# A change to a kernel

A Trainium2 kernel in raw Bass. Each change is traced through the code before it is run; then its result is given, and at the end why.

## The inputs

From the reference program:

~~~python
D_MODEL = 1024
BATCH = 1
SEQ = 1024
DEPTH = 1
DEC_BATCH = 8
DEC_SEQ = 16
PAST_LEN = 512
CHUNK = 64
HEAD_DIM = 64
N_HEADS = D_MODEL // HEAD_DIM
H_B = (5 * N_HEADS) // 16
H_C = (5 * N_HEADS) // 16
H_A = N_HEADS - H_B - H_C
D_MIX = N_HEADS * HEAD_DIM
D_IN = 3 * D_MIX + H_A
BAND_CHUNKS = 8
BAND = BAND_CHUNKS * CHUNK
REL_CLIP = 128
N_REL = 2 * REL_CLIP + 1
Q_BLOCK = 128
N_GROUPS = 4
EXPERTS_PER_GROUP = 4
N_EXPERTS = N_GROUPS * EXPERTS_PER_GROUP
TOP_K = 2
D_EXPERT = D_MODEL // 4
D_PLE = 256
FORGET_BIAS = 2.0
EPS = 1e-6
ATTN_SCALE = HEAD_DIM ** -0.5
NEG_INF = -1e30
kernel_name = 'streaming_hybrid_fox_band_stickbreak_hmoe'
~~~

The reference program's inputs, by name, type and shape:

~~~text
x_prompt: float32 [1, 1024, 1024]
x_sample: float32 [8, 16, 1024]
p_prompt: float32 [1, 1, 1024, 256]
p_sample: float32 [1, 8, 16, 256]
cache_a_k: float32 [1, 8, 512, 6, 64]
cache_a_v: float32 [1, 8, 512, 6, 64]
cache_a_logf: float32 [1, 8, 512, 6]
cache_b_k: float32 [1, 8, 512, 5, 64]
cache_b_v: float32 [1, 8, 512, 5, 64]
cache_c_k: float32 [1, 8, 512, 5, 64]
cache_c_v: float32 [1, 8, 512, 5, 64]
norm_mix: float32 [1, 1024]
w_in: float32 [1, 1024, 3078]
b_f: float32 [1, 6]
g_qa: float32 [1, 64]
g_ka: float32 [1, 64]
g_qb: float32 [1, 64]
g_kb: float32 [1, 64]
rel_bias: float32 [1, 5, 257]
g_mix_out: float32 [1, 1024]
w_out: float32 [1, 1024, 1024]
norm_ffn: float32 [1, 1024]
w_router_group: float32 [1, 1024, 4]
b_router_group: float32 [1, 4]
w_router_expert: float32 [1, 1024, 16]
b_router_expert: float32 [1, 16]
w_exp_gate: float32 [1, 16, 1024, 256]
w_exp_up: float32 [1, 16, 1024, 256]
w_exp_down: float32 [1, 16, 256, 1024]
w_ple: float32 [1, 256, 1024]
norm_ple: float32 [1, 1024]
w_ple_gate: float32 [1, 1024, 1024]
~~~

## The kernel

This version passes the check below. Parts that the changes do not touch are left out, as marked.

~~~python
from contextlib import ExitStack
import concourse.bass as bass
from concourse import mybir
F32 = mybir.dt.float32
F32R = mybir.dt.float32r
BF16 = mybir.dt.bfloat16
ACT = mybir.ActivationFunctionType
ALU = mybir.AluOpType
AX = mybir.AxisListType
ds = bass.ds
P = 128
D = 1024
KD = D // P
SEQ = 1024
NB, TS = 8, 16
PAST = 512
TOK = SEQ + NB * TS
NT = TOK // P
QT = SEQ // P
H, HD = 16, 64
HA, HB, HC = 6, 5, 5
# ... lines 22 to 24 left out
EXT = 768
PT = PAST // P
NE, NG, EG, DE = 16, 4, 4, 256
DP = 256
ROWS = 104
BS = 2 * ROWS
BLOCKS = (2 * TOK - NE) // BS + NE
PAIRS = (BLOCKS + 1) // 2
# ... lines 33 to 39 stand in the diff
SCALE = HD ** -0.5
def wait(e, sem, count, own=None):
# ... lines 42 to 44 left out
    if own is not None and not isinstance(count, int):
        e.sem_inc(own, 1)
class Steps:
    def __init__(self, e, sem, base, own=None):
        self.e, self.sem, self.base, self.n, self.own = e, sem, base, 0, own
    def then(self, ins):
        self.n += 1
        ins.then_inc(self.sem, 1)
        wait(self.e, self.sem, self.base + self.n, self.own)
# ... lines 54 to 83 left out
def fill_matrices(pool, c, s):
# ... lines 85 to 88 left out
        s.then(pool.affine_select(out=v, in_=v, compare_op=op, fill=fill, base=base,
                                  pattern=pattern, channel_multiplier=mult))
# ... lines 91 to 104 left out
    rows = c["block_rows"]
# ... lines 106 to 118 left out
def causal_scores(pe, c, score, qT, kT, q):
    two = range(2)
# ... lines 121 to 123 left out
    for lo in range(0, P * (q + 1), 512):
        hi = min(lo + 512, P * (q + 1))
        for e in two:
            rows = slice(HD * e, HD * e + HD)
# ... lines 128 to 130 left out
def projection(nc, c, a, dram, h, early):
    with ExitStack() as ctx:
        sb = lambda n, s, d=F32: ctx.enter_context(nc.sbuf_tensor(n, s, d))
        ps = lambda n, s: ctx.enter_context(nc.psum_tensor(n, s, F32))
        used = []
        def sem(n):
            used.append(ctx.enter_context(nc.semaphore(n)))
            return used[-1]
        two = range(2)
# ... lines 140 to 145 left out
        ZS, XS, QS = 4, 3, 4
# ... lines 147 to 153 left out
        late = h[:, 4:4 + XS, :].rearrange("p g n -> p (g n)")
        stage = [late[:, SEQ * u:SEQ * u + SEQ].rearrange("p (k n) -> p k n", k=KD) for u in range(XS)]
        biasx = late[0:HB, 0:EXT]
        cp = late[0:HA, 0:2 * SEQ].rearrange("h (i n) -> h i n", i=2)
# ... lines 158 to 177 left out
        tp = score[:, 0, :].rearrange("p (u n) -> p u n", u=2)
# ... lines 179 to 239 left out
        with nc.Block() as block:
# ... lines 241 to 409 left out
            def _(act):
# ... lines 411 to 420 left out
                def rows(n):
# ... lines 422 to 495 left out
            def _(dve):
# ... lines 497 to 515 left out
                def scale_heads(U):
# ... lines 517 to 527 left out
                    for i, (lo, hi) in enumerate(((0, na), (na, nh))):
                        if lo < hi:
                            part = row[:, HD * lo:HD * hi].rearrange("p (h d) -> p h d", d=HD)
                            ins = dve.tensor_tensor(part, part, gk[:, i, :].unsqueeze(1).to_broadcast([P, hi - lo, HD]), ALU.mult)
# ... lines 532 to 634 left out
    for half in range(2):
# ... lines 636 to 639 left out
def sample_values(pe, out, pt_new, pt_past, v, cv):
    both = v[:, QT, :].unsqueeze(1).to_broadcast([P, 2, HD])
    pe.matmul(out.rearrange("p (e d) -> p e d", d=HD), pt_new, both, start=True, stop=False, skip_group_check=True)
    for kt in range(PT):
        for j in range(NB // 2):
            rows = slice(2 * TS * j, 2 * TS * j + 2 * TS)
# ... lines 646 to 655 left out
def norm_heads(dve, row, sm, gmo, m2):
    for g, (h0, nh) in enumerate(GROUPS):
        cols = slice(HD * h0, HD * (h0 + nh))
        ins = dve.scalar_tensor_tensor(out=m2[:, cols], in0=row[:, cols], scalar=sm[:, g:g + 1], in1=gmo[:, cols],
                                       op0=ALU.mult, op1=ALU.mult)
    return ins
def heads(nc, c, a, dram, merged, released, early, late, mixw):
    name = "heads_"
    with ExitStack() as ctx:
        sb = lambda n, s, d=F32: ctx.enter_context(nc.sbuf_tensor(name + n, s, d))
        ps = lambda n, s: ctx.enter_context(nc.psum_tensor(name + n, s, F32))
        def sem(n):
            released.append(ctx.enter_context(nc.semaphore(name + n)))
            return released[-1]
        two = range(2)
# ... lines 671 to 683 left out
        spare = lambda i, n: early["ring"][:, NT * 2 * HD + P * i:NT * 2 * HD + P * (i + n)]
# ... lines 685 to 691 left out
        tp = ps("turn", [P, 2, 512])
# ... lines 693 to 698 left out
        for g, (h0, nh) in enumerate(pairs):
            if nh == 2:
                tiles = [(q, q) for q in ([0, 7, 3, 6, 2, 5, 1, 4] if band(g) else [7, 6, 5, 4, 0, 3, 1, 2] if forget(g) else [7, 0, 6, 1, 5, 2, 4, 3])]
            else:
                tiles = [(7, 0), (6, 1), (5, 2), (4, 3)]
# ... lines 704 to 758 left out
        with nc.Block() as block:
            @block.sync
            def _(sp):
                def load_tokens(g):
# ... lines 763 to 769 left out
                    else:
                        for t, src in ((qT, j), (kT, KD + j)):
                            for e in two:
                                rows = dram["qkT"][src, HD * (h0 % 2):HD * (h0 % 2) + HD, :]
# ... lines 774 to 776 left out
                    for e in range(nh):
                        if forget(g):
                            load_forget_bias(sp, dram, h0 + e, bias[u][:, e, :], bias_loaded[u])
                        elif band(g):
                            at = P * EXT * (h0 + e - HA)
                            rows = bass.AP(dram["bias"].tensor, at + P - 1, [[EXT - 1, P], [1, PAST + P]])
# ... lines 783 to 832 left out
            def _(pe):
                ident, identb = c["ident"], c["identb"]
                def scores(U):
# ... lines 836 to 846 left out
                    rows = lambda e: slice(HD * e, HD * e + HD)
# ... lines 848 to 852 left out
                    if not prompt(U):
# ... lines 854 to 859 left out
                        for e in parts(U):
                            for j in range(NB // 2):
                                some = slice(2 * TS * j, 2 * TS * j + 2 * TS)
# ... lines 863 to 869 left out
                    for i in two:
                        for e in parts(U):
                            some = keys(U, e)[4 * i:4 * i + 4]
# ... lines 873 to 894 left out
                def values(U):
# ... lines 896 to 903 left out
                    at = {b: x for x, b in enumerate(blocks[U])}
# ... lines 905 to 989 left out
            def _(dve):
# ... lines 991 to 1034 left out
                def write(U):
# ... lines 1036 to 1056 left out
                    rows = op[:, s, P:2 * P].rearrange("p (e d) -> p e d", d=HD)
# ... lines 1058 to 1064 left out
                    elif soft(U):
                        ins = dve.tensor_tensor(out(q[0]), rows, by.unsqueeze(2).to_broadcast([P, nh, HD]), ALU.mult)
# ... lines 1067 to 1069 left out
                for x in range(NU + 2):
# ... lines 1071 to 1089 left out
                    if x == NU - 2:
                        dve.wait_ge(mixw["gmo_loaded"], 16)
                        dve.wait_ge(mixw["m_scale"], 1)
                        norm_heads(dve, merged[:, 0, :], mixw["sm"][:, 0, :], mixw["gmo"], mixw["m2"]).then_inc(mixw["m_normed"], 1)
# ... lines 1094 to 1097 left out
def over_tile_steps(e, step):
# ... lines 1099 to 1102 left out
        step(2 * m + 1, 1, m)
    step(NT - 1, 0, NT // 2)
# ... lines 1105 to 1111 stand in the diff
        sem = lambda n: ctx.enter_context(nc.semaphore("mix_" + n))
        two = range(2)
        w_out, w_low, w_r, b_r, gmo, gff, gcol = (mixw[n] for n in ("w_out", "w_low", "w_r", "b_r", "gmo", "gff", "gcol"))
# ... lines 1115 to 1121 left out
        mT = [mixw["mT"]] + [pair_mT[n % 2][:, :, :] for n in range(1, NT)]
        mT_low = [mixw["mT_low"]] + [pair_low[n % 2][:, :, :] for n in range(1, NT)]
        hT = sb("hT", [P, KD, P])
# ... lines 1125 to 1131 stand in the diff
        x_loaded = [sem(f"x_loaded{u}") for u in two]
        act_chain, m_scale, m_normed, m_turned = (mixw[n] for n in ("act_chain", "m_scale", "m_normed", "m_turned"))
# ... lines 1134 to 1153 left out
        with nc.Block() as block:
            @block.sync
            def _(sp):
# ... lines 1157 to 1162 left out
                sp.dma_start(g_ple[:, :], a["norm_ple_cols"]).then_inc(gate_loaded, 16)
                for n in range(NT):
                    if n + 2 < NT:
                        load(n + 2)
# ... lines 1167 to 1172 stand in the diff
            def _(pe):
                def turn(src, dst, ready, copied, n, done):
# ... lines 1175 to 1231 left out
            def _(act):
                def scale_heads(n):
                    wait(act, m_normed, n - 1)
                    group_scale(act, c, merged[:, n, :], sq, sm[:, n % 2, :], act_chain, 6 * n)
                    act.sem_inc(m_scale, 1)
# ... lines 1237 to 1276 left out
            def _(dve):
# ... lines 1278 to 1281 left out
                def norm_rows(n):
                    dve.wait_ge(h_scale, n + 1)
                    wait(dve, x_stored[n % 2], 16 * (n // 2))
# ... lines 1285 to 1315 left out
                def lower(n, halves=two):
                    for half in halves:
# ... lines 1318 to 1320 left out
                        lo = mT_low[n][:, 4 * half:4 * half + 4, :].rearrange("p j n -> p (j n)")
                        dve.tensor_tensor(lo, tm[:, half, :], hi.bitcast(F32), ALU.subtract).then_inc(m_lowered, 1)
# ... lines 1323 to 1341 left out
            def _(pool):
# ... lines 1343 to 1347 left out
                pool.iota(counts_i["lane"][:, :], pattern=[[0, 1]], base=0, channel_multiplier=1).then_inc(iotas, 1)
# ... lines 1349 to 1358 left out
                pool.memset(zeros[:, :], 0.0).then_inc(zero_made, 1)
                pool.wait_ge(zero_made, 1)
                spread = zeros[:, :].unsqueeze(1).to_broadcast([ROWS, 4, D // 4])
                for j in range(4 * LEAST_PAIRS, 4 * PAIRS):
                    pool.dma_start(dram["grouped"][j * ROWS:(j + 1) * ROWS, :].rearrange("p (i n) -> p i n", i=4), spread)\
                        .then_inc(zeroed, 16)
# ... lines 1365 to 1371 stand in the diff
        sem = lambda n: ctx.enter_context(nc.semaphore("moe_" + n))
        two = range(2)
        U32 = mybir.dt.uint32
        LATE = NT - EARLY_PLE
        SB2 = 2 * SLOTBLOCKS
        FT = DE // P
# ... lines 1378 to 1383 stand in the diff
        spare = lambda lo, n: taken[:, lo:lo + n]
        t16, M1, M2 = (spare(NT * NE * i, NT * NE).rearrange("p (n g e) -> p n g e", n=NT, g=NG) for i in range(3))
        M, pos = (spare(NT * NE * i, NT * NE).rearrange("p (n e) -> p n e", n=NT) for i in (3, 4))
        cmp = spare(NT * NE * 5, NT * NE).rearrange("p (e n) -> p e n", e=NE)
        M12 = spare(NT * NE, 2 * NT * NE).rearrange("p (k n e) -> p k n e", k=2, n=NT)
# ... lines 1389 to 1391 left out
        before = sb("before", [P, NE + 1])
        first_two = sb("first_two", [P, 2, NE])
        owner_two = sb("owner_two", [P, 2])
        bown = sb("bown", [P, SLOTBLOCKS])
        half_ = sb("half", [P, 1])
        slotf, part = (sb(n, [P, 2, NT]) for n in ("slotf", "part"))
        part_i = sb("part_i", [P, 2, NT], mybir.dt.int32)
        part_b, row_b = (sb(n, [P, 2, NT], BF16) for n in ("part_b", "row_b"))
# ... lines 1400 to 1419 stand in the diff
        turned_x = sb("xT", [P, 2 * KD * BS])
        xT = [turned_x[:, KD * BS * u:KD * BS * u + KD * BS].rearrange("p (k n) -> p k n", k=KD) for u in two]
        half_words = lambda lo, n: turned_x[:, lo:lo + n // 2].bitcast(BF16)
        at_row = half_words(0, 2 * NT * ROWS).rearrange("p (k n r) -> p k n r", k=2, n=NT)
        at_part = half_words(NT * ROWS, 2 * NT * SB2).rearrange("p (k n b) -> p k n b", k=2, n=NT)
# ... lines 1425 to 1430 stand in the diff
        hid_high, hid_low = (sb(n, [P, FT * BS], F32R) for n in ("hid_high", "hid_low"))
# ... lines 1432 to 1438 stand in the diff
        hT_low = [hT_both[:, 2 * D + D * u:3 * D + D * u].rearrange("p (k n) -> p k n", k=KD) for u in two]
        wg_high = [sb(f"wg_high{i}", [P, KD, 512], F32R) for i in two]
        ssq = sb("ssq", [P, NT])
        rstd = sb("rstd", [P, NT])
# ... lines 1443 to 1449 stand in the diff
        chosen = sem("chosen")
        counted = sem("counted")
        owned = sem("owned")
        two_owned = sem("two_owned")
# ... lines 1454 to 1459 stand in the diff
        split_high = sem("split_high")
# ... lines 1461 to 1477 left out
        y_stored = sem("y_stored")
# ... lines 1479 to 1485 stand in the diff
        late_loaded = [sem(f"late_loaded{i}") for i in range(LATE)]
        pled_half = sem("pled_half")
        ple_copied = sem("ple_copied")
# ... lines 1489 to 1524 left out
        with nc.Block() as block:
            @block.sync
            def _(sp):
                def step(b, u, m, last):
                    if last != "past":
                        e = sp.value_load(owner[0:1, ds(b, 1)], min_val=0, max_val=NE - 1)
                        if isinstance(b, int) and b == 1:
                            sp.wait_ge(x_loaded, 32)
                            sp.wait_ge(late_pled, 2 * LATE)
# ... lines 1534 to 1536 left out
                        if isinstance(b, int) and b == 1:
                            for i in range(LATE):
                                sp.wait_ge(late_copied, 2 * i + 2)
                                sp.dma_start(dram["ple"][P * i:P * i + P, :], late_pq[i]).then_inc(late_stored, 16)
                    if last == "past":
                        wait(sp, upped, b - 1, own)
                        sp.dma_start(wp, a["w_ple"].rearrange("(k p) n -> p k n", p=P)).then_inc(wp_loaded, 16)
                        sp.dma_start(pT, a["pT"][0:EARLY_PLE].rearrange("i p k n -> p i k n")).then_inc(p_loaded, 16)
                    if not (isinstance(b, int) and b < 2):
                        wait(sp, y_taken, YC * (b - 1), own)
                        sp.dma_start(block_rows(b - 2), y).then_inc(y_stored, 16)
                    if last == "past":
# ... lines 1549 to 1567 stand in the diff
                    sp.dma_start(a["y"][(NT - 1) * P:NT * P, 512 * half:512 * half + 512],
                                 yo[:, (NT - 1) % 2, 512 * half:512 * half + 512]).then_inc(out_stored[(NT - 1) % 2], 16)
# ... lines 1570 to 1572 left out
            def _(pool):
                def gather(b, u):
                    second = isinstance(b, int) and b == 1
                    if isinstance(b, int) and b == 2:
                        pool.wait_ge(turned, TG)
# ... lines 1578 to 1584 stand in the diff
                        rows_of = lambda t: index[:, u, t:t + 1]
                    for t in two:
                        pool.indirect_dma_start(out=(xg_second if second else xg)[:, t, :], out_offset=None, in_=dram["x_rows"],
                                                in_offset=bass.IndirectOffsetOnAxis(ap=rows_of(t), axis=0))\
                            .then_inc(x_second_loaded if second else x_loaded, 16)
                def step(b, u, m, last):
# ... lines 1591 to 1596 left out
                    if isinstance(b, int) and b == 1:
                        pool.wait_ge(late_stored, 16 * LATE)
                    pool.dma_start(wd[u], a["w_ed"][ds(e, 1)].rearrange("a (f p) n -> p (a f) n", p=P))\
# ... lines 1600 to 1606 stand in the diff
                wait(pool, y_stored, 32 * pairs + 16, pool_turns)
                def gather_rows(n):
# ... lines 1609 to 1613 left out
                def scale(n):
# ... lines 1615 to 1617 left out
                    pool.tensor_tensor(rstd[:, n:n + 1], rstd[:, n:n + 1], counts["root"][:, :], ALU.pow).then_inc(scaled, 1)
# ... lines 1619 to 1625 left out
            def _(pe):
# ... lines 1627 to 1677 left out
                        up(u, 1, 0)
                        up(u, 1, 1).then_inc(upped, 1)
# ... lines 1680 to 1686 stand in the diff
                    pe.wait_ge(p_loaded, 16)
                    for half in halves:
                        if n == 0 and half == 1:
                            pe.wait_ge(y_taken, 2 * YC * pairs)
                        wait(pe, ple_copied, 2 * n + half - 1)
# ... lines 1692 to 1705 left out
                def gate(n, half):
# ... lines 1707 to 1710 left out
                    for k in range(KD):
                        for i, (xs, ws) in enumerate(((hT, wg), (hT_low, wg_high), (hT, wg_high))):
                            mm = pe.matmul(gu[:, u, half, :], xs[u][:, k, :], ws[half][:, k, :],
                                           start=(k == 0 and i == 0), stop=(k == KD - 1 and i == 2))
                    if half == 1:
# ... lines 1716 to 1743 stand in the diff
                pe.wait_ge(wp_loaded, 16)
                pe.wait_ge(y_taken, 2 * YC * pairs - 1)
                for n in range(EARLY_PLE - 1):
                    ple(n)
# ... lines 1748 to 1757 left out
            def _(act):
                def copies(b, u):
                    for g in range(TG):
                        act.wait_ge(turned, TG * b + g + 1)
                        wait(act, upped, b - 1)
                        act.activation(xT[u][:, 2 * g:2 * g + 2, :].rearrange("p j n -> p (j n)"), tp[:, g % 2, 0:2 * BS],
                                       ACT.Copy).then_inc(copied, 1)
                def step(b, u, m, last):
                    if behind(b):
# ... lines 1767 to 1769 left out
                        act.activation(sig[:, :], gu[:, uu, 0, 0:FT * BS], ACT.Sigmoid).then_inc(opened, 1)
# ... lines 1771 to 1773 left out
                        act.activation(last_high if last == "past" else hid_high[:, :], sig[:, :], ACT.Copy).then_inc(raised, 1)
                    if last is None:
                        copies(b + 1, 1 - u)
                    if last != "past":
                        act.wait_ge(down_loaded[u], 16 * (m + 1))
                        wait(act, downed, YC * (b - 1))
                        act.activation(wd_high[u], wd[u], ACT.Copy).then_inc(down_split, 1)
# ... lines 1781 to 1787 stand in the diff
                        wait(act, gated, n - 1)
                        act.activation(hT[n % 2][:, 4 * half:4 * half + 4, :].rearrange("p j n -> p (j n)"), tp[:, half, :],
                                       ACT.Copy).then_inc(h_copied, 1)
# ... lines 1791 to 1800 left out
                def open_last():
                    n = NT - 1
                    act.wait_ge(scaled, n + 1)
                    wait(act, finished, n - 1)
                    for half in two:
# ... lines 1806 to 1811 stand in the diff
                for i in two:
# ... lines 1813 to 1828 stand in the diff
                    copy_ple(n)
                copy_ple(EARLY_PLE - 1, (0,))
                copy_rows(0)
                copy_ple(EARLY_PLE - 1, (1,))
# ... lines 1833 to 1840 left out
            def _(dve):
# ... lines 1842 to 1848 left out
                def take(b, to):
                    if to is y:
                        wait(dve, y_stored, 16 * b)
                    for t in two:
                        for half in two:
                            dve.wait_ge(downed, YC * b + 2 * t + half + 1)
                            dve.tensor_copy(to[:, t, 512 * half:512 * half + 512], yp[0:ROWS, half, :]).then_inc(y_taken, 1)
                def step(b, u, m, last):
                    if not behind(b):
                        split()
                    else:
# ... lines 1860 to 1863 left out
                        dve.tensor_tensor(sig[:, :], sig[:, :], gu[:, uu, 1, 0:FT * BS], ALU.mult).then_inc(multiplied, 1)
# ... lines 1865 to 1873 left out
                    if last != "past":
                        dve.wait_ge(down_split, b + 1)
                        dve.tensor_tensor(wd_low[u], wd[u], wd_high[u].bitcast(F32), ALU.subtract).then_inc(down_lowered, 1)
                def add_first():
# ... lines 1878 to 1882 left out
                    for half, signal in ((0, half_added), (1, added)):
                        some = slice(512 * half, 512 * half + 512)
                        dve.scalar_tensor_tensor(out=h[:, 0, some], in0=rows[0][:, 1, some], scalar=gates[:, 1, 0:1],
                                                 in1=h[:, 0, some], op0=ALU.mult, op1=ALU.add).then_inc(signal, 1)
# ... lines 1887 to 1893 left out
                def lower(n):
                    for half in two:
# ... lines 1896 to 1898 left out
                        lo = hT_low[n % 2][:, 4 * half:4 * half + 4, :].rearrange("p j n -> p (j n)")
                        dve.tensor_tensor(lo, tp[:, half, :], hi.bitcast(F32), ALU.subtract).then_inc(h_lowered, 1)
                def finish(n):
                    u = n % 2
                    s = Steps(dve, finish_chain, n)
                    if n < EARLY_PLE:
                        dve.wait_ge(ple_copied, 2 * n + 2)
                    else:
# ... lines 1907 to 1913 stand in the diff
                    u = n % 2
                    s = Steps(dve, finish_chain, n)
                    dve.wait_ge(late_loaded[n - EARLY_PLE], 16)
                    wait(dve, out_stored[u], 16 * (n // 2))
# ... lines 1918 to 1924 stand in the diff
                bc = lambda x: x.unsqueeze(2).to_broadcast([P, NT, 4])
                G = logits[:, :, 0:NG]
                E4 = logits[:, :, NG:].rearrange("p n (g e) -> p n g e", e=EG)
                desc_b = counts["desc"][:, :].unsqueeze(1).to_broadcast([P, NT, 4])
# ... lines 1929 to 1935 left out
                kn = lambda x: x[:, :, :, :].rearrange("p k n b -> p (k n) b")
# ... lines 1937 to 1948 left out
                dve.sem_inc(chosen, 1)
                t(dve.tensor_tensor(ge[:, :, :], G, bc(mg[:, :]), ALU.subtract))
                t(dve.tensor_tensor(m1[:, :], m2[:, :], m1[:, :], ALU.subtract))
                dve.sem_inc(to_act, 1)
# ... lines 1953 to 1963 left out
                t(dve.tensor_tensor(both, both, pos[:, :, :].unsqueeze(1).to_broadcast([P, 2, NT, NE]), ALU.mult))
                t(dve.tensor_reduce(slotf[:, :, :], both, AX.X, ALU.add))
                t(dve.tensor_scalar(part[:, :, :], slotf[:, :, :], -0.5 * (ROWS - 1), 1.0 / ROWS, ALU.add, ALU.mult))
                t(dve.tensor_copy(part_i[:, :, :], part[:, :, :]))
# ... lines 1968 to 1988 stand in the diff
                t(dve.tensor_tensor(token_f[:, :], token_f[:, :], tab[0:ROWS, SB2:2 * SB2], ALU.add))
                t(dve.tensor_copy(table[:, :], token_f[:, :]))
                dve.sem_inc(table_ready, 1)
                t(dve.tensor_tensor(bcmp[:, :, :], counts["block"][:, 0:SLOTBLOCKS].unsqueeze(2).to_broadcast([P, SLOTBLOCKS, NE]),
# ... lines 1993 to 1998 left out
                dve.sem_inc(owned, 1)
# ... lines 2000 to 2016 left out
def program(nc, a, dram):
    with ExitStack() as ctx:
        sb = lambda n, s, d=F32: ctx.enter_context(nc.sbuf_tensor(n, s, d))
        sem = lambda n: ctx.enter_context(nc.semaphore(n))
# ... lines 2021 to 2024 left out
        logits = sb("logits", [P, NT, NG + NE])
        gates = sb("gates", [P, 2, NT])
        slots = sb("slots", [P, 2, NT], mybir.dt.uint32)
        owner = sb("owner", [1, SLOTBLOCKS + 1], mybir.dt.int32)
        merged = h
        counts = {n: sb(n + "_counts", [P, w]) for n, w in COUNTS + (("ones", NE), ("root", 1), ("fresh", NE * NT))}
        counts |= {n + "_b": sb(n + "_counts_b", [P, dict(COUNTS)[n]], BF16) for n in ("block", "row")}
        g_ple = sb("norm_ple_cols", [P, KD])
        with nc.sbuf_tensor("w_gate_raw", [P, 2, KD, 512], F32) as raw:
            wg_raw = [raw[:, i, :, :] for i in range(2)]
        wg = [sb(n, [P, KD, 512], F32R) for n in ("w_high", "w_low")]
        with ExitStack() as both:
            early = {"w_high": wg[0], "w_low": wg[1]}
            early |= {n: both.enter_context(nc.sbuf_tensor(n, [P, 4 * 512], F32)) for n in ("ring", "z")}
# ... lines 2039 to 2051 left out
            early["score"] = attention.enter_context(nc.psum_tensor("score", [P, 2, SEQ], F32))
            released = projection(nc, c, a, dram, h, early)
            sbb = lambda n, s, d=F32: both.enter_context(nc.sbuf_tensor(n, s, d))
            with nc.sbuf_tensor("past1", [P, KD * 512], F32) as past1, nc.sbuf_tensor("w_out1", [P, KD, 512], F32) as wide:
# ... lines 2056 to 2058 left out
            late = {"kT1": k1[:, :], "v1": v1[:, :].rearrange("p (n w) -> p n w", n=NT),
                    "ckT1": past1[:, 0:NB // 2 * PAST].rearrange("p (j n) -> p j n", j=NB // 2),
                    "cv1": past1[:, NB // 2 * PAST:KD * 512].rearrange("p (b t d) -> p b t d", b=NB, t=PT)}
            mixw = {"w_out": [past1[:, :].rearrange("p (k n) -> p k n", k=KD), wide[:, :, :]],
# ... lines 2063 to 2065 left out
            mixw |= {n: wg[0][:, 2 * i:2 * i + 2, :].rearrange("p a (b n) -> p (a b) n", n=P)
                     for n, i in (("mT", 1), ("mT_low", 2))}
            mixw["score"] = early["score"]
            mixw |= {n: sem(n) for n in ("gmo_loaded", "act_chain", "m_scale", "m_normed", "m_turned")}
# ... lines 2070 to 2078 stand in the diff
    from concourse.bass_utils import run_bass_kernel_spmd
    i = {k: np.asarray(v) for k, v in inputs.items()}
    x = np.concatenate([i["x_prompt"][0], i["x_sample"].reshape(NB * TS, D)])
    p = np.concatenate([i["p_prompt"][0, 0], i["p_sample"][0].reshape(NB * TS, DP)])
    kc = np.concatenate([i["cache_a_k"][0], i["cache_b_k"][0], i["cache_c_k"][0]], axis=2)
    vc = np.concatenate([i["cache_a_v"][0], i["cache_b_v"][0], i["cache_c_v"][0]], axis=2)
    cols = lambda v: v[0].reshape(-1, P).T
# ... lines 2086 to 2108 left out
    arrays, a, dram = {}, {}, {}
# ... lines 2110 to 2114 left out
    for name, shape in scratch.items():
        dram[name] = nc.dram_tensor("scratch_" + name, shape, F32, kind="Internal").ap()
# ... lines 2117 to 2119 left out
    def rows(t, lo, n, prompt, keep=0):
# ... lines 2121 to 2129 left out
~~~

## The check

Each version is built for the chip and then run in the instruction-level simulator with its race detector on. The run must end, and the outputs must be finite and agree with the reference within bounds. A version can fail by a data race, a semaphore race, a deadlock, NaN or inf, wrong values, a read of memory that it has not written, or a refusal by the build. The simulator fills memory that was never written with NaN and refuses most reads of bytes that still belong to an earlier tile.

## Change 1, to the kernel above

~~~diff
--- before.py
+++ after.py
@@ -33,7 +33,8 @@
 LEAST_PAIRS = ((2 * TOK + BS - 1) // BS + 1) // 2
 SLOTBLOCKS = 2 * PAIRS + 2
 COUNTS = (("desc", 4), ("step", NT), ("block", 2 * SLOTBLOCKS), ("row", ROWS), ("tile", NT), ("lane", 1))
-EARLY_PLE = 5
+EARLY_PLE = 4
+KEPT = 4
 OPEN = (7, 6, 5)
 EPS = 1e-6
 NEG = -1e30
@@ -1105,7 +1106,7 @@
     step(NT, 1, NT // 2)
 def among(x):
     return not isinstance(x, int) or 0 <= x < NT
-def mixing(nc, c, a, dram, merged, h, logits, released, mixw, x_stored, wg_raw, g_ple, counts, gate_loaded):
+def mixing(nc, c, a, dram, merged, h, logits, released, mixw, x_stored, wg_raw, g_ple, counts, gate_loaded, first_loaded):
     with ExitStack() as ctx:
         sb = lambda n, s, d=F32: ctx.enter_context(nc.sbuf_tensor("mix_" + n, s, d))
         ps = lambda n, s: ctx.enter_context(nc.psum_tensor("mix_" + n, s, F32))
@@ -1125,7 +1126,7 @@
         sq = mixw["spare"][:, 0:D]
         sm = mixw["sm"]
         sh = sb("sh", [P, 2])
-        zeros = mixw["spare"][0:ROWS, D:D + D // 4]
+        zeros = sb("zeros", [ROWS, D // 4])
         tm, tx = (mixw["score"][:, i, :].rearrange("p (u n) -> p u n", u=2) for i in two)
         om = ps("om", [P, 2, 512])
         lg = ps("lg", [P, 512])
@@ -1167,6 +1168,10 @@
                     if n in (2, 4):
                         i = n // 2 - 1
                         sp.dma_start(wg_raw[i], gv[:, :, 512 * i:512 * i + 512]).then_inc(gate_loaded, 16)
+                    if n == 5:
+                        sp.dma_start(mixw["wp"], a["w_ple"].rearrange("(k p) n -> p k n", p=P)).then_inc(first_loaded, 16)
+                        sp.dma_start(mixw["pT"], a["pT"][EARLY_PLE:EARLY_PLE + KEPT].rearrange("i p k n -> p i k n"))\
+                          .then_inc(first_loaded, 16)
                     sp.wait_ge(x_normed, n + 1)
                     sp.dma_start(dram["x_rows"][n * P:n * P + P, :], xn[:, n % 2, :]).then_inc(x_stored[n % 2], 16)
             @block.tensor
@@ -1365,7 +1370,7 @@
                 for s in released:
                     pool.sem_clear(s)
                 pool.wait_ge(zeroed, 16 * 4 * (PAIRS - LEAST_PAIRS))
-def moe(nc, c, a, dram, h, logits, gates, slots, owner, x_stored, wg_raw, wg, g_ple, counts, gate_loaded):
+def moe(nc, c, a, dram, h, logits, gates, slots, owner, x_stored, wg_raw, wg, g_ple, counts, gate_loaded, first_loaded):
     with ExitStack() as ctx:
         sb = lambda n, s, d=F32: ctx.enter_context(nc.sbuf_tensor("moe_" + n, s, d))
         ps = lambda n, s: ctx.enter_context(nc.psum_tensor("moe_" + n, s, F32))
@@ -1378,6 +1383,7 @@
         KP = DP // P
         TG = KD // 2
         YC = 4
+        second_up = sb("second_up", [P, 4 * D])
         ge, gs, t4, gh, le, l2, oh1, oh2 = (sb(n, [P, NT, 4]) for n in ("ge", "gs", "t4", "gh", "le", "l2", "oh1", "oh2"))
         mg, m1, m2, pg, w1, den = (sb(n, [P, NT]) for n in ("mg", "m1", "m2", "pg", "w1", "den"))
         taken = sb("y", [P, 2 * D])
@@ -1400,20 +1406,23 @@
         token_f = sb("token_f", [ROWS, SB2])
         table = sb("table", [ROWS, SB2], U32)
         index = sb("index", [ROWS, 2, 2], U32)
+        first_f = sb("first_f", [ROWS, 4])
+        first_table = sb("first_table", [ROWS, 4], U32)
         lane, tiles = counts["lane"], counts["tile"]
-        with nc.sbuf_tensor("moe_room_low", [P, 14 * D], F32R) as low:
-            wd_low = [low[:, 8 * D + 2 * D * u:10 * D + 2 * D * u].rearrange("p (f n) -> p f n", f=FT) for u in two]
-        room = sb("room", [P, 14 * D])
+        with nc.sbuf_tensor("moe_room_low", [P, 10 * D], F32R) as low:
+            wd_low = [low[:, 4 * D + 2 * D * u:6 * D + 2 * D * u].rearrange("p (f n) -> p f n", f=FT) for u in two]
+        room = sb("room", [P, 10 * D])
         cols = lambda lo, n: room[:, lo:lo + n]
-        wgu = [cols(4 * D * u, 4 * D).rearrange("p (k f) -> p k f", k=KD) for u in two]
-        wd = [cols(8 * D + 2 * D * u, 2 * D).rearrange("p (f n) -> p f n", f=FT) for u in two]
-        xg, xg_second = (s[0:ROWS, :].rearrange("p (t n) -> p t n", t=2) for s in (cols(12 * D, 2 * D), taken[:, :]))
-        wp_first = cols(4 * D, 2 * D).rearrange("p (k n) -> p k n", k=KP)
-        pT_first = cols(6 * D, LATE * DP).rearrange("p (i k n) -> p i k n", i=LATE, k=KP)
+        wgu = [w.rearrange("p (k f) -> p k f", k=KD) for w in (cols(0, 4 * D), second_up[:, :])]
+        wd = [cols(4 * D + 2 * D * u, 2 * D).rearrange("p (f n) -> p f n", f=FT) for u in two]
+        xg, xg_second = (s[0:ROWS, :].rearrange("p (t n) -> p t n", t=2) for s in (cols(8 * D, 2 * D), taken[:, :]))
+        wp_first = second_up[:, 0:2 * D].rearrange("p (k n) -> p k n", k=KP)
+        pT_first = [second_up[:, lo:lo + DP].rearrange("p (k n) -> p k n", k=KP)
+                    for lo in [3 * D + DP * i for i in range(KEPT)] + [2 * D + DP * i for i in range(LATE - KEPT)]]
         wp = cols(0, 2 * D).rearrange("p (k n) -> p k n", k=KP)
         pT = cols(2 * D, EARLY_PLE * DP).rearrange("p (i k n) -> p i k n", i=EARLY_PLE, k=KP)
-        pq = cols(4 * D, 6 * D).rearrange("p (n d) -> p n d", n=6)
-        rows = [cols(10 * D + 2 * D * u, 2 * D).rearrange("p (k n) -> p k n", k=2) for u in two]
+        pq = [second_up[:, D * i:D * i + D] for i in range(4)] + [cols(4 * D + D * i, D) for i in two]
+        rows = [cols(6 * D + 2 * D * u, 2 * D).rearrange("p (k n) -> p k n", k=2) for u in two]
         yo = taken[:, :].rearrange("p (u n) -> p u n", u=2)
         with nc.sbuf_tensor("moe_last_hid", [P, 2 * KD * BS], F32R) as last_hid:
             last_high, last_low = (last_hid[:, FT * BS * i:FT * BS * i + FT * BS] for i in two)
@@ -1425,6 +1434,9 @@
         token = half_words(NT * (ROWS + SB2), 4 * NT * SB2).rearrange("p (k n i b) -> p k n i b", k=2, n=NT, i=2)
         at = NT * (ROWS + 3 * SB2)
         bcmp = turned_x[:, at:at + SLOTBLOCKS * NE].rearrange("p (b e) -> p b e", b=SLOTBLOCKS)
+        at += SLOTBLOCKS * NE
+        at_first = half_words(at, 2 * NT * 4).rearrange("p (k n b) -> p k n b", k=2, n=NT)
+        token_first = half_words(at + NT * 4, 4 * NT * 4).rearrange("p (k n i b) -> p k n i b", k=2, n=NT, i=2)
         sq = turned_x[:, 0:D]
         gate_e = [turned_x[:, D + D * u:2 * D + D * u] for u in two]
         sig = sb("sig", [P, FT * BS])
@@ -1432,7 +1444,7 @@
         y = taken[0:ROWS, :].rearrange("p (t n) -> p t n", t=2)
         y_last = xg
         with nc.sbuf_tensor("moe_late_ple", [P, 4 * D], F32) as late_ple:
-            late_pq = [cols(10 * D + D * i, D) if i < 2 else late_ple[:, D * i:D * i + D] for i in range(LATE)]
+            late_pq = [cols(6 * D + D * i, D) if i < 2 else late_ple[:, D * (i - 2):D * (i - 1)] for i in range(LATE)]
         hT_both = sb("wd_high", [P, 4 * D], F32R)
         wd_high = [hT_both[:, 2 * D * u:2 * D * u + 2 * D].rearrange("p (f n) -> p f n", f=FT) for u in two]
         hT = [hT_both[:, D * u:D * u + D].rearrange("p (k n) -> p k n", k=KD) for u in two]
@@ -1443,7 +1455,7 @@
         tp = ps("tp", [P, 2, 512])
         gu = ps("gu", [P, 2, 2, 512])
         yp = ps("yp", [P, 2, 512])
-        rank, cp, tab = yp[:, 0, :], yp[:, 1, :], tp[:, 0, :]
+        rank, cp, tab, first_tab = yp[:, 0, :], yp[:, 1, :], tp[:, 0, :], tp[:, 1, :]
         chain = sem("route_chain")
         to_act = sem("to_act")
         from_act = sem("from_act")
@@ -1454,6 +1466,9 @@
         at_part_made = sem("at_part_made")
         at_row_made = sem("at_row_made")
         lanes_made = sem("lanes_made")
+        tiles_made = sem("tiles_made")
+        first_tabled = sem("first_tabled")
+        first_ready = sem("first_ready")
         tabled = sem("tabled")
         indexed = sem("indexed")
         table_ready = sem("table_ready")
@@ -1479,7 +1494,7 @@
         dve_chain = sem("dve_chain")
         wp_loaded = sem("wp_loaded")
         p_loaded = sem("p_loaded")
-        first_loaded = sem("first_loaded")
+        last_loaded = sem("last_loaded")
         late_pled = sem("late_pled")
         late_copied = sem("late_copied")
         late_stored = sem("late_stored")
@@ -1549,19 +1564,20 @@
                         for t in two:
                             wait(sp, y_taken, YC * b - 2 + 2 * t, own)
                             sp.dma_start(block_rows(b - 1)[:, t, :], y_last[:, t, :]).then_inc(y_stored, 16)
-                sp.dma_start(wp_first, a["w_ple"].rearrange("(k p) n -> p k n", p=P)).then_inc(first_loaded, 16)
-                sp.dma_start(pT_first, a["pT"][EARLY_PLE:NT].rearrange("i p k n -> p i k n")).then_inc(first_loaded, 16)
+                for i in range(KEPT, LATE):
+                    sp.dma_start(pT_first[i], a["pT"][EARLY_PLE + i]).then_inc(last_loaded, 16)
                 sp.wait_ge(two_owned, 1)
                 over_blocks(sp, step, begun=True)
                 def load_late(n):
-                    sp.dma_start(pq[:, n % 6, :], dram["ple"][P * (n - EARLY_PLE):P * (n - EARLY_PLE) + P, :])\
+                    sp.dma_start(pq[n % 6], dram["ple"][P * (n - EARLY_PLE):P * (n - EARLY_PLE) + P, :])\
                       .then_inc(late_loaded[n - EARLY_PLE], 16)
                 for n in range(NT - 1):
                     sp.wait_ge(finished, n + 1)
                     sp.dma_start(a["y"][n * P:n * P + P, :], yo[:, n % 2, :]).then_inc(out_stored[n % 2], 16)
                     if n == 0:
-                        load_late(EARLY_PLE)
-                    if EARLY_PLE < n + 6 < NT:
+                        for i in range(EARLY_PLE, 6):
+                            load_late(i)
+                    if n + 6 < NT:
                         load_late(n + 6)
                 for half in two:
                     sp.wait_ge(finished, NT + half)
@@ -1578,7 +1594,10 @@
                     elif not second:
                         wait(pool, turned, TG * b, pool_turns)
                     if isinstance(b, int):
-                        rows_of = lambda t: table[:, 2 * b + t:2 * b + t + 1]
+                        if b == 2:
+                            pool.wait_ge(table_ready, 1)
+                        source = first_table if b < 2 else table
+                        rows_of = lambda t: source[:, 2 * b + t:2 * b + t + 1]
                     else:
                         pool.tensor_copy(index[:, u, :], table[:, ds(2 * b, 2)]).then_inc(indexed, 1)
                         wait(pool, indexed, b - 2, pool_turns)
@@ -1600,7 +1619,7 @@
                         .then_inc(down_loaded[u], 16)
                 for u in two:
                     pool.wait_ge(x_stored[u], 16 * ((NT + 1 - u) // 2))
-                pool.wait_ge(table_ready, 1)
+                pool.wait_ge(first_ready, 1)
                 gather(0, 0)
                 gather(1, 1)
                 pairs = over_blocks(pool, step)
@@ -1680,7 +1699,7 @@
                 def late(i, half):
                     wait(pe, late_copied, 2 * i + half - 3)
                     for k in range(KP):
-                        mm = pe.matmul(gu[:, i % 2, half, :], pT_first[:, i, k, :], wp_first[:, k, 512 * half:512 * half + 512],
+                        mm = pe.matmul(gu[:, i % 2, half, :], pT_first[i][:, k, :], wp_first[:, k, 512 * half:512 * half + 512],
                                        start=(k == 0), stop=(k == KP - 1))
                     mm.then_inc(late_pled, 1)
                 def ple(n, halves=two):
@@ -1716,28 +1735,40 @@
                         mm.then_inc(gated, 1)
                     elif n == NT - 1:
                         mm.then_inc(last_half, 1)
+                pe.wait_ge(first_loaded, 32)
+                for i in two:
+                    late(i, 0)
+                    late(i, 1)
                 pe.wait_ge(chosen, 1)
                 ranks = rank[:, 0:NT * NE].rearrange("p (n e) -> p n e", e=NE)
                 pe.matmul(cp[:, 0:NE], c["ones"][:, :], S[:, NT - 1, :], start=True, stop=True)
                 pe.matmul(ranks, c["keep_stick"][:, :], M[:, :, :], start=True, stop=False, skip_group_check=True)
                 pe.matmul(ranks[:, 1:NT, :], c["ones"][:, :], S[:, 0:NT - 1, :], start=False, stop=True, skip_group_check=True)\
                   .then_inc(counted, 1)
-                pe.wait_ge(first_loaded, 32)
-                late(0, 0)
-                late(0, 1)
-                late(1, 0)
+                late(2, 0)
+                late(2, 1)
+                for k in two:
+                    pe.wait_ge(at_row_made, k + 1)
+                    for n in range(NT):
+                        mm = pe.matmul(first_tab[0:ROWS, 0:8], at_row[:, k, n, :],
+                                       token_first[:, k, n, :, :].rearrange("p a b -> p (a b)"),
+                                       start=(k == 0 and n == 0), stop=(k == 1 and n == NT - 1))
+                mm.then_inc(first_tabled, 1)
+                late(3, 0)
+                late(3, 1)
+                pe.wait_ge(tiles_made, 1)
                 pe.wait_ge(lanes_made, 1)
                 for k in two:
-                    pe.wait_ge(at_row_made, k + 1)
                     for n in range(NT):
                         mm = pe.matmul(tab[0:ROWS, 0:2 * SB2], at_row[:, k, n, :],
                                        token[:, k, n, :, :].rearrange("p a b -> p (a b)"),
                                        start=(k == 0 and n == 0), stop=(k == 1 and n == NT - 1))
                 mm.then_inc(tabled, 1)
-                late(1, 1)
-                for i in range(2, LATE):
+                pe.wait_ge(last_loaded, 16 * (LATE - KEPT))
+                for i in range(KEPT, LATE):
                     late(i, 0)
                     late(i, 1)
+                pe.wait_ge(first_ready, 1)
                 pe.wait_ge(table_ready, 1)
                 turn(0, 0, 0, range(TG))
                 pairs = over_blocks(pe, step)
@@ -1781,7 +1812,7 @@
                 def copy_ple(n, halves=two):
                     for half in halves:
                         act.wait_ge(pled_half, 2 * n + half + 1)
-                        act.activation(pq[:, n % 6, 512 * half:512 * half + 512], yp[:, half, :], ACT.Copy).then_inc(ple_copied, 1)
+                        act.activation(pq[n % 6][:, 512 * half:512 * half + 512], yp[:, half, :], ACT.Copy).then_inc(ple_copied, 1)
                 def copy_rows(n):
                     for half in two:
                         act.wait_ge(h_turned, 2 * n + half + 1)
@@ -1806,6 +1837,11 @@
                         act.wait_ge(gated if half else last_half, n + 1 if half else 1)
                         act.activation(gate_e[n % 2][:, 512 * half:512 * half + 512], gu[:, n % 2, half, :], ACT.Sigmoid,
                                        scale=rstd[:, n:n + 1]).then_inc(gate_opened, 1)
+                def copy_late(i, half):
+                    act.wait_ge(late_pled, 2 * i + half + 1)
+                    act.activation(late_pq[i][:, 512 * half:512 * half + 512], gu[:, i % 2, half, :], ACT.Copy).then_inc(late_copied, 1)
+                copy_late(0, 0)
+                copy_late(0, 1)
                 act.wait_ge(gate_loaded, 16 * 3)
                 for u in two:
                     act.wait_ge(x_stored[u], 16 * ((NT + 1 - u) // 2))
@@ -1813,16 +1849,17 @@
                     for k in range(KD):
                         act.activation(wg_high[i][:, k, :], wg_raw[i][:, k, :], ACT.Copy, scale=g_ple[:, k:k + 1])\
                            .then_inc(split_high, 1)
+                        if k in (2, 5):
+                            copy_late(i + 1, k // 3)
                 act.wait_ge(to_act, 1)
                 act.activation(gs[:, :, :], ge[:, :, :], ACT.Exp)
                 act.activation(w1[:, :], m1[:, :], ACT.Exp).then_inc(from_act, 1)
                 act.wait_ge(at_part_made, 1)
                 act.activation(token[:, :, :, 1, :].rearrange("p k n b -> p (k n) b"),
                                at_part[:, :, :, :].rearrange("p k n b -> p (k n) b"), ACT.Copy, scale=lane[:, :]).then_inc(lanes_made, 1)
-                for i in range(LATE):
-                    for half in two:
-                        act.wait_ge(late_pled, 2 * i + half + 1)
-                        act.activation(late_pq[i][:, 512 * half:512 * half + 512], gu[:, i % 2, half, :], ACT.Copy).then_inc(late_copied, 1)
+                for i in range(3, LATE):
+                    copy_late(i, 0)
+                    copy_late(i, 1)
                 copies(0, 0)
                 over_blocks(act, step)
                 for n in range(EARLY_PLE - 1):
@@ -1907,7 +1944,7 @@
                         dve.wait_ge(late_loaded[n - EARLY_PLE], 16)
                     dve.wait_ge(gate_opened, n + 1)
                     wait(dve, out_stored[u], 16 * (n // 2))
-                    s.then(dve.tensor_tensor(yo[:, u, :], pq[:, n % 6, :], gate_e[u], ALU.mult))
+                    s.then(dve.tensor_tensor(yo[:, u, :], pq[n % 6], gate_e[u], ALU.mult))
                     dve.tensor_tensor(yo[:, u, :], yo[:, u, :], h[:, n, :], ALU.add).then_inc(finished, 1)
                 def finish_last():
                     n = NT - 1
@@ -1918,7 +1955,7 @@
                     for half in two:
                         some = slice(512 * half, 512 * half + 512)
                         dve.wait_ge(gate_opened, n + half + 1)
-                        s.then(dve.tensor_tensor(yo[:, u, some], pq[:, n % 6, some], gate_e[u][:, some], ALU.mult))
+                        s.then(dve.tensor_tensor(yo[:, u, some], pq[n % 6][:, some], gate_e[u][:, some], ALU.mult))
                         dve.tensor_tensor(yo[:, u, some], yo[:, u, some], h[:, n, some], ALU.add).then_inc(finished, 1)
                 s = Steps(dve, chain, 0)
                 t = s.then
@@ -1968,21 +2005,32 @@
                 t(dve.tensor_copy(part_b[:, :, :], part_i[:, :, :]))
                 t(dve.scalar_tensor_tensor(out=row_b[:, :, :], in0=part_b[:, :, :], scalar=-float(ROWS), in1=slotf[:, :, :],
                                            op0=ALU.mult, op1=ALU.add))
-                t(dve.tensor_tensor(kn(at_part), counts["block_b"][:, :].unsqueeze(1).to_broadcast([P, 2 * NT, SB2]),
-                                    part_b[:, :, :].rearrange("p k n -> p (k n)").unsqueeze(2).to_broadcast([P, 2 * NT, SB2]),
-                                    ALU.is_equal))
-                dve.sem_inc(at_part_made, 1)
+                parts_of = lambda w: (counts["block_b"][:, 0:w].unsqueeze(1).to_broadcast([P, 2 * NT, w]),
+                                      part_b[:, :, :].rearrange("p k n -> p (k n)").unsqueeze(2).to_broadcast([P, 2 * NT, w]),
+                                      ALU.is_equal)
+                tiles_of = lambda w: tiles[:, :].unsqueeze(1).unsqueeze(3).to_broadcast([P, 2, NT, w])
+                t(dve.tensor_tensor(kn(at_first), *parts_of(4)))
+                t(dve.tensor_tensor(token_first[:, :, :, 0, :], at_first[:, :, :, :], tiles_of(4), ALU.mult))
+                t(dve.tensor_scalar(token_first[:, :, :, 1, :].rearrange("p k n b -> p (k n) b"), kn(at_first), lane[:, :], None,
+                                    ALU.mult))
+                for k in two:
+                    t(dve.tensor_tensor(at_row[:, k, :, :], counts["row_b"][:, :].unsqueeze(1).to_broadcast([P, NT, ROWS]),
+                                        row_b[:, k, :].unsqueeze(2).to_broadcast([P, NT, ROWS]), ALU.is_equal))
+                    dve.sem_inc(at_row_made, 1)
                 t(dve.tensor_tensor(first_two[:, :, :], counts["block"][:, 0:2].unsqueeze(2).to_broadcast([P, 2, NE]),
                                     cum.unsqueeze(1).to_broadcast([P, 2, NE]), ALU.is_ge))
                 t(dve.tensor_reduce(owner_two[:, :], first_two[:, :, :], AX.X, ALU.add))
                 t(dve.tensor_copy(owner[:, 0:2], owner_two[0:1, :]))
                 dve.sem_inc(two_owned, 1)
-                t(dve.tensor_tensor(token[:, :, :, 0, :], at_part[:, :, :, :],
-                                    tiles[:, :].unsqueeze(1).unsqueeze(3).to_broadcast([P, 2, NT, SB2]), ALU.mult))
-                for k in two:
-                    t(dve.tensor_tensor(at_row[:, k, :, :], counts["row_b"][:, :].unsqueeze(1).to_broadcast([P, NT, ROWS]),
-                                        row_b[:, k, :].unsqueeze(2).to_broadcast([P, NT, ROWS]), ALU.is_equal))
-                    dve.sem_inc(at_row_made, 1)
+                dve.wait_ge(first_tabled, 1)
+                t(dve.tensor_scalar(first_f[:, :], first_tab[0:ROWS, 0:4], float(P), None, ALU.mult))
+                t(dve.tensor_tensor(first_f[:, :], first_f[:, :], first_tab[0:ROWS, 4:8], ALU.add))
+                t(dve.tensor_copy(first_table[:, :], first_f[:, :]))
+                dve.sem_inc(first_ready, 1)
+                t(dve.tensor_tensor(kn(at_part), *parts_of(SB2)))
+                dve.sem_inc(at_part_made, 1)
+                t(dve.tensor_tensor(token[:, :, :, 0, :], at_part[:, :, :, :], tiles_of(SB2), ALU.mult))
+                dve.sem_inc(tiles_made, 1)
                 t(dve.tensor_copy(slots[:, :, :], slotf[:, :, :]))
                 dve.wait_ge(tabled, 1)
                 t(dve.tensor_scalar(token_f[:, :], tab[0:ROWS, 0:SB2], float(P), None, ALU.mult))
@@ -2070,9 +2118,13 @@
             heads(nc, c, a, dram, merged, released, early, late, mixw)
             x_stored = [sem(f"x_rows_stored{u}") for u in range(2)]
             gate_loaded = sem("gate_loaded")
-            mixing(nc, c, a, dram, merged, h, logits, released, mixw, x_stored, wg_raw, g_ple, counts, gate_loaded)
+            first_loaded = sem("first_ple_loaded")
+            mixw["wp"] = early["ring"][:, :].rearrange("p (k n) -> p k n", n=D)
+            mixw["pT"] = early["z"][:, D:D + KEPT * DP].rearrange("p (i k n) -> p i k n", i=KEPT, n=P)
+            mixing(nc, c, a, dram, merged, h, logits, released, mixw, x_stored, wg_raw, g_ple, counts, gate_loaded, first_loaded)
             attention.close()
-        moe(nc, c, a, dram, h, logits, gates, slots, owner, x_stored, wg_raw, [w[:, :, :] for w in wg], g_ple, counts, gate_loaded)
+        moe(nc, c, a, dram, h, logits, gates, slots, owner, x_stored, wg_raw, [w[:, :, :] for w in wg], g_ple, counts, gate_loaded,
+            first_loaded)
 def kernel(**inputs):
     import numpy as np
     import concourse.bacc as bacc
~~~

### Trace

1. The hunks in order.
   - Constants: `EARLY_PLE` 5→4, so `LATE = NT - EARLY_PLE` goes 4→5; `KEPT = 4`.
   - `mixing`: new argument `first_loaded`; `zeros` becomes its own tensor; at n == 5, SP loads `mixw["wp"]` and `mixw["pT"]`.
   - `moe` SBUF: `second_up` [P,4D]; `room` 14D→10D; new places for `wgu`, `wd`, `xg`, `wp_first`, `pT_first`, `pq`, `rows`; new `first_f`, `first_table`, `at_first`, `token_first`.
   - `late_pq[i]`, i ≥ 2: was `late_ple[:, D*i:D*i+D]`, now `late_ple[:, D*(i-2):D*(i-1)]`.
   - PSUM `first_tab = tp[:, 1, :]`; semaphores `tiles_made`, `first_tabled`, `first_ready`, `last_loaded`.
   - SP: loads only `pT_first[4]`; `load_late` indices.
   - Pool: the first two gathers use `first_table` and wait for `first_ready`.
   - PE: late(0), late(1) first; late(2), the small table product, late(3), the full table, late(4).
   - ACT: `copy_late` spread through the weight split.
   - DVE: small table before the full one; `at_part` moved later.
   - `program`: views of `ring` and `z`; `first_loaded` is created outside.

2. Early loads. `mixw["wp"]` is `ring`, 2048 words, viewed [P,2,1024]. `mixw["pT"]` is `z[:, D:2D]`, 4·256 = 1024 words. In `moe`, `wp_first` is `second_up` 0..2D and `pT_first[0..3]` is 3D..4D. With `ring` and `z` adjacent, `z` words D..2D are words 3D..4D of the pair, which matches. `second_up` is the first tensor shown allocated in `moe`, though lines between are not all printed; the address match is consistent with them. `pT_first[4]` is 2D..2D+256, outside the kept data. PE waits `first_loaded, 32` (two loads of 16), and `last_loaded, 16 * (LATE - KEPT)` = 16. All increments are needed for either threshold, so neither can pass on a partial load.

3. `zeros` was in `mixw["spare"]` at D..; it moves out, consistent with `z[:, D:2D]` now receiving `pT`. Whether `sq = spare[:, 0:D]` lies in the lower half of `z` rests on an unprinted definition. The memset and its reader name the new tensor, and `zero_made` orders them. Closed for the printed part.

4. Sizes of the small table. BLOCKS = 2288 // 208 + 16 = 27, PAIRS = 14, SLOTBLOCKS = 30, SB2 = 60. `at` = 9·(104+180) = 2556; plus 30·16 = 480 gives 3036. `at_first` takes 36 words to 3072, `token_first` 72 words to 3144. `turned_x` holds 2·8·208 = 3328. Fits. `parts_of(4)` compares with `block_b[:, 0:4]`, so columns 0..3 match slots of blocks 0 and 1, read by `2*b + t` ≤ 3. The product has 8 columns: 0..3 tile, 4..7 lane, as DVE reads them. Values up to 127 and tiles up to 8 are exact in bf16.

5. Could PE and ACT cycle? PE late(i,half) waits `late_copied >= 2i+half-3`: late(0), late(1,0) wait on ≤ 0 with (1,1) also on 0; late(2,0) needs 1; late(3,1) needs 4; late(4,1) needs 6. ACT copies (0,0), (0,1), then (1,0), (1,1) in the split i=0, (2,0), (2,1) in i=1. (2,0) needs `late_pled` 5, which PE gives after `counted`, itself after DVE's `chosen`. `chosen` precedes `to_act` on DVE. PE's wait for `lanes_made` comes after late(3); ACT makes it after `at_part_made`, which DVE reaches after `first_tabled`, which PE signalled before late(3). late(3,1) needs 4 copies, all before `to_act`. No cycle closes.

6. PSUM. `first_tab` is bank 1 of `tp`, `tab` bank 0, `rank`/`cp` in `yp`, and the late products in the four `gu` banks. DVE reads `first_tab` while PE may write `gu`: different banks. PE waits `first_ready` and `table_ready` before `turn(0, ...)` overwrites `tp`. Closed.

7. Tail buffers. `pq[0..3]` is in `second_up`, `pq[4..5]` is `room` 4D..6D (`wd[0]`). At n=0 SP loads 4 and 5, then 6 into `pq[0]`, after `finished >= 1`; n=1 loads 7 into `pq[1]`, n=2 loads 8 into `pq[2]`. Each replaced entry has been consumed by `finish(n)`. `rows` is 6D..10D, disjoint from these.

8. `late_pq` now. Entries 0 and 1 are `room` 6D..8D, which is `wd[1]`. `late_ple` is a 4D tensor opened and closed just before `hT_both = sb("wd_high", [P, 4 * D], F32R)`, so `wd_high` takes the same bytes, and `wd_high[u]` is `hT_both[:, 2 * D * u:2 * D * u + 2 * D]`. Before, entries 2 and 3 lay at 2D..4D: all in `wd_high[1]`. Now entries 2 and 3 lie at 0..2D, exactly `wd_high[0]`, and entry 4 at 2D..3D, in `wd_high[1]`.

9. Who reads them? SP in its step for b == 1: `sp.dma_start(dram["ple"][P * i:P * i + P, :], late_pq[i]).then_inc(late_stored, 16)`, for i = 0..4, after `late_copied >= 2i+2`. Who overwrites them? ACT in `step`: `act.wait_ge(down_loaded[u], 16 * (m + 1))`, `wait(act, downed, YC * (b - 1))`, `act.activation(wd_high[u], wd[u], ACT.Copy)`.

10. Trip b=1, u=1: `down_loaded[1]` comes from Pool's load of `wd[1]`, behind `if isinstance(b, int) and b == 1: pool.wait_ge(late_stored, 16 * LATE)`, now 80 for five stores. So `wd_high[1]` is ordered after every store; entry 4 is safe, and so are entries 0 and 1.

11. Trip b=0, u=0: `down_loaded[0] >= 16` comes from Pool's load of `wd[0]` in step 0, before the b == 1 wait. `downed` is compared with -4, no wait. Does anything else hold ACT back? `copies(0, 0)`, and `copies(1, 1)` if `last is None`, wait on `turned`, which depends on tables and gathered rows. In the printed lines those gathers wait for `x_stored` and `first_ready`, not `late_stored`. PE's turns need the late products pled, not stored. The only printed wait on `late_stored` is Pool's at b == 1. Unprinted Pool lines 1591 to 1596 precede it; nothing shown has them wait for the stores in step 0.

12. So ACT may write `wd_high[0]` while SP's DMAs still read `late_pq[2]` and `late_pq[3]`. ACT wrote both itself, but the DMA read is asynchronous: the Trainium skill says a DMA's data movement is known finished only at its full completion semaphore. ACT never receives that, directly or through another engine, before b=0's write. On a bad schedule the stored PLE rows for tiles 6 and 7 would hold down weights; on a good one the values are right but the pair remains unordered.

13. Weighing. The tables, late-copy counts and tail slots close. The unordered pair in step 12 exists on every schedule as a missing order, and a race detector should report it before any output comparison. Remaining doubt lies in unprinted lines of the Pool and PE steps. The forecast is a data race on `wd_high[0]` against the stores of `late_pq[2]` and `late_pq[3]`.

Verdict before the run: it fails with a data race (chance of passing: 13 in 100).

### Result

The version read memory that it had not written, or went out of bounds.

~~~text
RuntimeError: Attempt to read data for sbuf tensor moe_second_up (id: 98) accessed memory that's potentially conflicting with
  - z (line 2086, 
~~~

## Trying a fix

The message, cut after `z (line 2086,`, refuses a read through `moe_second_up` (id 98) of bytes still belonging to `z`. In `mixing`, SP fills `mixw["pT"]`, a view of `z`, and `mixw["wp"]`, a view of `ring`. The change reads the same addresses in `late` through `second_up`, which never wrote them. Its new `wp_first` and `pT_first[0..3]` lines set this off; step 2 matched only addresses. The kept data must be read through the handles that wrote it, as `wg_raw` is, without another load. `pT_first[4]` is written and read through `second_up` and stays. Steps 8 to 12 hold as a second fault: `wd_high[0]` covers `late_pq[2]` and `late_pq[3]`, so ACT needs `late_stored` at 80 before its first `wd_high` write.

~~~diff
--- before.py
+++ after.py
@@ -1371,5 +1371,5 @@
                     pool.sem_clear(s)
                 pool.wait_ge(zeroed, 16 * 4 * (PAIRS - LEAST_PAIRS))
-def moe(nc, c, a, dram, h, logits, gates, slots, owner, x_stored, wg_raw, wg, g_ple, counts, gate_loaded, first_loaded):
+def moe(nc, c, a, dram, h, logits, gates, slots, owner, x_stored, wg_raw, wg, g_ple, counts, gate_loaded, first_loaded, kept):
     with ExitStack() as ctx:
         sb = lambda n, s, d=F32: ctx.enter_context(nc.sbuf_tensor("moe_" + n, s, d))
@@ -1417,7 +1417,8 @@
         wd = [cols(4 * D + 2 * D * u, 2 * D).rearrange("p (f n) -> p f n", f=FT) for u in two]
         xg, xg_second = (s[0:ROWS, :].rearrange("p (t n) -> p t n", t=2) for s in (cols(8 * D, 2 * D), taken[:, :]))
-        wp_first = second_up[:, 0:2 * D].rearrange("p (k n) -> p k n", k=KP)
-        pT_first = [second_up[:, lo:lo + DP].rearrange("p (k n) -> p k n", k=KP)
-                    for lo in [3 * D + DP * i for i in range(KEPT)] + [2 * D + DP * i for i in range(LATE - KEPT)]]
+        wp_first, kept_pT = kept
+        pT_first = [kept_pT[:, i, :, :] for i in range(KEPT)]
+        pT_first += [second_up[:, lo:lo + DP].rearrange("p (k n) -> p k n", k=KP)
+                     for lo in [2 * D + DP * i for i in range(LATE - KEPT)]]
         wp = cols(0, 2 * D).rearrange("p (k n) -> p k n", k=KP)
         pT = cols(2 * D, EARLY_PLE * DP).rearrange("p (i k n) -> p i k n", i=EARLY_PLE, k=KP)
@@ -1809,4 +1810,6 @@
                         act.wait_ge(down_loaded[u], 16 * (m + 1))
                         wait(act, downed, YC * (b - 1))
+                        if isinstance(b, int) and b == 0:
+                            act.wait_ge(late_stored, 16 * LATE)
                         act.activation(wd_high[u], wd[u], ACT.Copy).then_inc(down_split, 1)
                 def copy_ple(n, halves=two):
@@ -2125,5 +2128,5 @@
             attention.close()
         moe(nc, c, a, dram, h, logits, gates, slots, owner, x_stored, wg_raw, [w[:, :, :] for w in wg], g_ple, counts, gate_loaded,
-            first_loaded)
+            first_loaded, (mixw["wp"], mixw["pT"]))
 def kernel(**inputs):
     import numpy as np
~~~

The kept operands now have one handle for write and read, and no byte is added. The count 80 is five full stores, and ACT makes all ten late copies before waiting for them, so its wait should close no cycle. The new risk is a wait in the left-out lines of SP's step 1 that depends on ACT's step 0. Another is an earlier user of `ring` still active at `n == 5`. The first outweighs neither visible cure. Chance of passing: 66 in 100.

The patched version passed the check.

The run confirms that the read is accepted and the added wait closes no cycle; nothing was run on a chip. The handle edits change only the names through which the kept bytes are read; by the inferred addresses the operands stay where they were, so for this read they satisfy the check and change nothing for a chip. The wait was not tested alone, so the second race is unproven. It waits for five stores where two need it, but all five raise one semaphore, so no lower count shows that those two are complete. "Which never wrote them" holds only before `late`: the `wgu[1]` load and `pq` write there later.

## Why change 1 failed

The rule is the printed check's own: it "refuses most reads of bytes that still belong to an earlier tile", so for such a read the name under which bytes were last written decides, not their address. Before the change `moe` both loaded and read this data through `room`, which kept writer and reader under one name. For this read only the checker objects: the bytes would be the right ones and `first_loaded, 32` orders them (not run; the addresses are inferred).

The trace in hindsight. Step 2 went wrong. It found that `mixw["pT"]` is `z[:, D:2D]` and that `pT_first[0..3]` is `second_up` 3D..4D, then accepted "which matches". It never asked under which name the bytes had been written.

Step 13's forecast is also false: `late(0, 0)` stands ahead of all block steps on PE and needs no block step to run, and the refusal of this read is what the check reported.

The race of steps 8 to 12 was never reported. On the printed lines it looks real, since entries 2 and 3 moved to 0..2D. The patched version orders it with a wait on `late_stored`, and no run shows what happens without that wait. The original `late_ple[:, D * i:D * i + D]` would keep entries 2 and 3 in `wd_high[1]`, behind Pool's `late_stored` wait, but entry 4 would then run past the 4D tensor. The counts in steps 4, 5 and 7 hold.

To carry over. When a load is moved into an earlier phase and its data is read later through a tensor allocated over the same bytes, check that the reader uses the tensor that was written, since matching addresses do not satisfy this checker.
